# A change to a kernel

A Trainium2 kernel in raw Bass. Each change is traced through the code before it is run; then its result is given, and at the end why.

## The inputs

From the reference program:

~~~python
D_MODEL = 2048
BATCH = 1
SEQ = 256
DEPTH = 1
ATTN_HEAD_DIM = 64
D_ATTN = D_MODEL // 2
N_ATTN_HEADS = D_ATTN // ATTN_HEAD_DIM
ROT_DIM = ATTN_HEAD_DIM // 4
ROPE_THETA = 500000.0
DILATED_PATTERNS = ((128, 1), (512, 4), (2048, 16))
ATTN_BLOCK = 128
SSM_HEAD_DIM = 64
D_SSM = D_MODEL // 2
N_SSM_HEADS = D_SSM // SSM_HEAD_DIM
SSM_GROUPS = 4
SSM_STATE = 128
CONV_WIDTH = 4
SSD_CHUNK = 128
D_CONV = D_SSM + 2 * SSM_GROUPS * SSM_STATE
DT_MIN = 1e-3
DT_MAX = 1e-1
D_MIX = D_ATTN + D_SSM
D_IN = 3 * D_ATTN + D_SSM + D_CONV + N_SSM_HEADS
N_MEM = 256
N_CROSS_HEADS = 4
CROSS_HEAD_DIM = 128
D_CROSS = N_CROSS_HEADS * CROSS_HEAD_DIM
D_FF = 4 * D_MODEL
EPS = 1e-6
D_RNN = D_MODEL
RNN_BLOCKS = 16
RNN_BLOCK = D_RNN // RNN_BLOCKS
RNN_CONV = 4
LRU_C = 8.0
HEAD_DIM = 128
N_HEADS = D_MODEL // HEAD_DIM
N_KV_HEADS = 4
GROUP = N_HEADS // N_KV_HEADS
IDX_HEADS = 16
IDX_DIM = 64
TOPK_MAX = 256
Q_BLOCK = 128
ROPE_FRAC = 4
FFN_CONV = 3
LN_EPS = 1e-5
D_IN_2 = sum(SPLITS)
def setup_inputs(seed=0):
    out = dict(first_inputs(seed))
    for name, value in second_inputs(seed + 1).items():
        if name != "x":
            out[name + "_2"] = value
    return out
def setup_inputs(seed=0):
    import zlib
    import numpy as np
    out = dict(_drawn_inputs(seed))
    spreads = {}
    factors = {'g_cross': 6.183, 'g_mem': 4.419, 'g_cq': 4.916, 'g_ck': 6.498}
    for name, (base, spread) in spreads.items():
        noise = np.random.default_rng([zlib.crc32(name.encode()), seed]).standard_normal(out[name].shape)
        drawn = base * np.exp(spread * noise) if base else spread * noise
        out[name] = jnp.asarray(drawn.astype(out[name].dtype))
    for name, factor in factors.items():
        out[name] = (out[name] * factor).astype(out[name].dtype)
    return out
~~~

## The kernel

This version passes the check below. Parts that the changes do not touch are left out, as marked.

~~~python
from contextlib import ExitStack
import numpy as np
import concourse.bass as bass
from concourse import mybir
F32 = mybir.dt.float32
F32R = mybir.dt.float32r
I32 = mybir.dt.int32
ALU = mybir.AluOpType
ACT = mybir.ActivationFunctionType
AX_X = mybir.AxisListType.X
RAW = 5
RING = 4
# ... lines 13 to 33 left out
def col_layout():
    names = [("conv_w", 64), ("conv_b", 16), ("lru_ba", 16), ("lru_bi", 16), ("ffn_wg", 132), ("ffn_bg", 44),
# ... lines 36 to 38 left out
             ("ln1_b", 16), ("ffn_wu", 132), ("ffn_bu", 44), ("ln2_g", 16), ("ln2_b", 16)]
# ... lines 40 to 44 left out
NORM_PAIRS = (8, 4, 8, 8, 8)
NORM_ROW = (0, 1, 2, 3, 0)
SHARED = {
    "hn_scale": "qk_scale", "hn_rs": "qk_rs", "hn_gain": "qk_gain", "lam_x": "dt_x", "lam_one": "dt_one",
    "lam_end": "dt_end", "xr_taps": "xbc_taps", "gr_poly": "xs_mul", "gr_gelu": "cb_mask", "gr_mul": "z_scale",
    "rn_mul": "z_silu", "at_mul": "ssd_mask", "mg_lo": "ms_lo", "up_sq": "ssd_out", "up_lo": "xbc_silu",
# ... lines 51 to 60 stand in the diff
    out = []
    def add(job, c, n):
        for k in range(n):
            out.append((job, c, k, n))
    for c in range(4):
        add("xbc", c, 8)
# ... lines 67 to 90 left out
    for r, (c0, n) in enumerate(ROUNDS):
        for c in range(c0, c0 + n):
            add("w_gate2", c, 8)
            add("w_lin2", c, 8)
        for c in range(4):
            add("w_down2", 4 * r + c, 2 * n)
# ... lines 97 to 102 stand in the diff
         "ssm_spread", "qk_sum", "qk_spread", "qk_rot", "sm_qk", "sm_tr", "sm_av", "hn_sum", "hn_spread", "qi_rot",
         "kw_pe", "ix_qk", "lru_pe", "ln_mean", "ln_mrow", "ln_s1", "ln_s2", "ln_rows"}
class Bufs:
    def __init__(self, n, slots, wait):
        self.n, self.wait, self.load, self.booked, self.of, self.over = n, wait, [0] * slots, [], {}, {}
    def span(self, take, give):
        return range(take, max(give + self.wait, take + 1))
    def book(self, key, take, give, step, count):
        for t in self.span(take, give):
            self.load[t] += 1
            assert self.load[t] <= self.n, key
        self.booked.append((take, give, key, step, count))
# ... lines 115 to 121 left out
class Plan:
    def __init__(self):
# ... lines 124 to 135 left out
        self.high_at, self.low_at = {}, {}
        new = self.first["w_gate2", 0]
        for g in range(4, len(self.grans)):
            high = {new + 2: self.slot[new - 1] + 2, new + 3: self.slot[new - 1] + 3}
            low = {new + 2: self.slot[new - 1] + 2, new + 3: self.slot[new - 1] + 4}
            low.update((n, self.slot[n - 1]) for n in range(new + 4, new + 9))
# ... lines 142 to 148 stand in the diff
    def count(self, job, c=0):
        return self.last[job, c] + 1
    def put(self, step, unit, slot):
        assert self.latest.get(step, 0) <= slot < self.slots, (step, unit, slot)
        self.latest[step] = slot
        self.count_of[step] = self.count_of.get(step, 0) + 1
        self.due.setdefault(step, {}).setdefault(slot, []).append(unit)
    def chain(self, t, unit, steps, *bufs, apart=()):
        off = [0]
        for one, two in zip(steps, steps[1:]):
            off.append(off[-1] + (two not in ON_PE or one in ON_PE or two in apart))
        t = max([t] + [self.latest.get(step, 0) - o for step, o in zip(steps, off)])
        at = [(pool, key, off[steps.index(take)], steps.index(give)) for pool, key, take, give in bufs]
# ... lines 162 to 165 left out
        for pool, key, a, i in at:
            pool.book(key, t + a, t + off[i], steps[i], self.count_of[steps[i]])
# ... lines 168 to 176 left out
    def __call__(self, step, slot):
        return self.due.get(step, {}).get(slot, ())
def norm_steps(P, n, sq):
    acc, add = None, 0
    for u, t in enumerate(sq):
        t = max(t, P.latest.get(f"norm_sq{n}", 0))
# ... lines 183 to 188 left out
        else:
            was, add = add, max(t, add) + 1
            P.put(f"norm_add{n}", u, add)
            P.T.book(("norm", n, u), t, add, f"norm_add{n}", u)
# ... lines 193 to 195 left out
    end = P.chain(add + 2, n, ("norm_sum", "norm_rs", "norm_spread", "norm_row"),
                  (P.B, ("norm", n), "norm_sum", "norm_row"))
    for s in range(acc, add + 1):
        P.T.load[s] -= 1
    P.T.book(("norm", n, 0), acc, [t for t, x in P.due["norm_sum"].items() if n in x][0], "norm_sum", n + 1)
# ... lines 201 to 203 left out
def head_steps(P, u, t):
# ... lines 205 to 209 left out
    for H in heads(u):
        bufs += [(P.P, ("sm", H), "sm_max", "sm_tr"), (P.T, ("sm", H), "sm_copy", "sm_av"),
                 (P.B, ("sm_qk", H), "sm_qk", "sm_exp" if cross else "sm_max"),
                 (P.B, ("sm_tr", H), "sm_tr", "sm_copy"),
                 (P.B, ("sm_av", H), "sm_av", "co_l" if cross else "sm_out")]
    return P.chain(t, u, steps, *bufs, apart=("sm_tr",) if 4 <= u < 8 else ())
def ln_steps(P, l, job, c0, add, u0):
    e = [P.end(job, c0 + c) for c in range(4)]
    t = P.chain(e[0] + 3, l, ("ln_mean", "ln_mu", "ln_mrow", "ln_shiftrow"),
                (P.B, ("ln_mean", l), "ln_mean", "ln_shiftrow"))
# ... lines 220 to 223 left out
    for u in range(8):
# ... lines 225 to 227 left out
        if 1 <= u < 6:
            acc = max(acc, sq[u]) + 1
            P.put("ln_acc", (l, u), acc)
            P.T.book(("ln_sq", l, u), sq[u], acc, "ln_acc", 6 * l + u)
# ... lines 232 to 235 left out
    late = max(s1 + 1, sq[7] + 1)
    P.put("ln_s1", l, s1)
    P.T.book(("ln_x", l), one, s1, "ln_s1", l + 1)
    P.T.book(("ln_sq", l, 0), sq[0], s1, "ln_s1", l + 1)
    for u in (6, 7):
        P.T.book(("ln_sq", l, u), sq[u], late, "ln_s2", l + 1)
# ... lines 242 to 247 stand in the diff
        P.put("ln_y", (l, u), t)
        if l == 0:
            P.put("ln_hi", u, t)
            P.put("ln_lo", u, t)
        P.put("ln_fin", (l, u), end)
        P.T.book(("ln_y", l, u), t, end, "ln_fin", 8 * l + u + 1)
def make_plan():
    P = Plan()
    E, T, B = P.end, P.T, P.B
# ... lines 257 to 265 left out
    acs = P.chain(E("dt") + 1, 0, ("dt_copy", "dt_rows", "dt_x", "dt_exp", "dt_one", "dt_ln", "dt_end", "dt_sums",
                                   "dt_acs"),
                  (T, ("dt",), "dt_copy", "dt_rows"), (B, ("dt_rows",), "dt_rows", "dt_x"),
                  (B, ("dt_sums",), "dt_sums", "dt_acs"))
# ... lines 270 to 274 left out
    P.chain(E("z", 1) - 4, 0, ("rope_angle", "rope_sin", "rope_sin_act", "rope_cos", "rope_cos_act"),
            (T, ("rope",), "rope_angle", "rope_cos_act"))
    for j in range(8):
        t = E("qkqk"[j // 2], j // 4) + 1 + j % 2
        rope.append(P.chain(t, j, ("qk_scale", "qk_sq", "qk_sum", "qk_rs", "qk_wide", "qk_spread", "qk_gain", "qk_rot",
                                   "qk_rope"),
                            (T, ("qk", j), "qk_sq", "qk_rope"), (B, ("qk", j), "qk_sum", "qk_rope")))
# ... lines 282 to 284 left out
    for g in range(4):
        P.chain(conv + 1 + g, g, ("cb_pe", "cb_mask"), (B, ("cb", g), "cb_pe", "cb_mask"))
        xs = P.chain(max(acs, conv + 1) + g, g, ("xs_pe", "xs_mul"), (B, ("xs", g), "xs_pe", "xs_mul"))
    t = max(xs + 1, z0 + 1)
    for u in range(8):
        t = max(t, (z0, z0 + 1, z - 1, z)[u // 2] + 1)
        bufs = [(B, ("ssd_spread", u), "ssd_spread", "ssd_exp"), (T, ("ssd", u), "ssd_out", "ssd_out")]
        for h in (2 * u, 2 * u + 1):
            bufs += [(P.P, ("ssd", h), "ssd_exp", "ssd_y"), (B, ("ssd_y", h), "ssd_y", "ssd_out")]
        t = P.chain(t, u, ("ssd_spread", "ssd_exp", "ssd_mask", "ssd_y", "ssd_out"), *bufs) - 1
        if u % 2:
            ssm = P.chain(t + 4, u // 2, ("ssm_sq", "ssm_sum", "ssm_rs", "ssm_spread", "ssm_gain"),
                          (T, ("ssm", u // 2), "ssm_sq", "ssm_sum"), (B, ("ssm", u // 2), "ssm_sum", "ssm_gain"))
# ... lines 298 to 320 left out
    for u in range(4):
        P.chain(E(("w_ck", "w_cq")[u // 2]) + 1 + u % 2, u,
                ("hn_scale", "hn_sq", "hn_sum", "hn_rs", "hn_spread", "hn_gain"),
                (T, ("hn", u), "hn_sq", "hn_sum"), (B, ("hn", u), "hn_sum", "hn_gain"))
    for b in range(2):
        P.put("cv_copy", b, E("w_cv") + 1)
    for h in range(4):
        head_steps(P, 8 + h, P.latest["hn_gain"] + 1)
# ... lines 329 to 344 left out
    for u in range(4):
        qi = P.chain(E("qi", u // 2) + 1 + u % 2, u, ("qi_copy", "qi_rot", "qi_rope"),
# ... lines 347 to 390 left out
        P.chain(max([s for s, x in P.due["at_mul"].items() if u in x][0], P.slot[P.first["att", 3] + u]) + 1, u,
                ("mg_hi", "mg_lo"))
# ... lines 393 to 406 left out
class Signals:
    def __init__(self, nc, ctx, plan):
        self.nc, self.ctx, self.plan, self.sems = nc, ctx, plan, {}
    def __getitem__(self, step):
        while step in SHARED:
            step = SHARED[step]
        if step not in self.sems:
            self.sems[step] = self.ctx.enter_context(self.nc.semaphore("s_" + step))
# ... lines 415 to 424 left out
    def wait_ge(self, sem, value):
        if self.seen.get(sem.name, 0) < value:
            self.seen[sem.name] = value
            self.e.wait_ge(sem, value)
# ... lines 429 to 437 left out
def two(x):
    return x.rearrange("p (a t) -> p a t", a=2)
def flat(x):
    return x.rearrange("p a t -> p (a t)")
def twice(x):
    return x.unsqueeze(1).to_broadcast([128, 2, 256])
def f32(x):
    return x.bitcast(F32)
def program(nc, A):
    CL, CN = cst_layout()
    VL, VN = col_layout()
    P = make_plan()
    ctx = ExitStack()
    with ctx:
# ... lines 452 to 457 left out
        stat = sb("stat", [128, 24])
        xT = sb("xT", [128, 16, 256])
# ... lines 460 to 463 left out
        rb = sb("rb", [128, 4, 256])
# ... lines 465 to 513 left out
        def V(name, i=0, n=1):
            a, _ = VL[name]
            return cols[:, a + i:a + i + n]
# ... lines 517 to 520 left out
        def T(*key):
            return Ts[P.T.of[key]]
        def S(*key):
            return ps[4 + P.B.of[key]]
# ... lines 525 to 532 left out
        def free_S(on, *key):
            if P.B.over[key]:
                on.wait_ge(*s(*P.B.over[key]))
# ... lines 536 to 605 left out
        def sync(e):
# ... lines 607 to 614 left out
            for f in range(2, 16, 2):
                e.dma_start(xT[:, f:f + 2, :], A["xT"][:, f:f + 2, :]).then_inc(s[f"x{f // 2}"], 16)
                if f // 2 < RAW:
                    load(f // 2)
            def lru_load(n):
                if n >= 4:
                    on.wait_ge(*s("lru_pe", n - 3))
                e.dma_start(lw[:, n % 4, :, :], A["lru"][n]).then_inc(s[f"lw{n % 4}"], 16)
            for t in range(P.slots):
# ... lines 624 to 648 left out
                for l, u in P("ln_fin", t):
                    if l == 1:
                        on.wait_ge(*s("ln_fin", 8 + u + 1))
                        e.dma_start(A["out"][:, 2 * u:2 * u + 2, :], xT[:, 2 * u:2 * u + 2, :]).then_inc(s["out"], 16)
            on.wait_ge(s["out"], 128)
        def tensor(e):
# ... lines 655 to 660 left out
            def spread(out, col):
                return tr(out, col.to_broadcast([128, 128]))
# ... lines 663 to 668 left out
            def pair_over(job, c):
# ... lines 670 to 705 left out
                elif job == "rnn":
                    on.wait_ge(*s("rn_tanh", 2 * c + 2))
# ... lines 708 to 827 left out
            def dt_rows(_):
# ... lines 829 to 832 left out
                m.then_inc(s["dt_rows"], 1)
# ... lines 834 to 840 left out
            def xs_pe(g):
# ... lines 842 to 848 left out
                m.then_inc(s["xs_pe"], 1)
            def cb_pe(g):
# ... lines 851 to 854 left out
                mm(out[:, 256:384], xbc[:, 8 + g, 128:256], xbc[:, 12 + g, 128:256]).then_inc(s["cb_pe"], 1)
# ... lines 856 to 884 left out
            def qk_sum(j):
# ... lines 886 to 892 left out
                m.then_inc(s["qk_sum"], 1)
            def qk_spread(j):
# ... lines 895 to 900 left out
                m.then_inc(s["qk_spread"], 1)
            def qk_rot(j):
                on.wait_ge(*s("qk_gain", j + 1))
                mm(S("qk", j)[:, :], C("rot64"), pair(*qk_of(j))).then_inc(s["qk_rot"], 1)
# ... lines 905 to 930 left out
            def sm_av(u):
# ... lines 932 to 938 left out
                for H in heads(u):
                    free_S(on, "sm_av", H)
# ... lines 941 to 946 left out
            def hn_sum(u):
                sq = T("hn", u)
                on.wait_ge(*s("hn_sq", u + 1))
                free_S(on, "hn", u)
                for i in range(2):
                    m = token_sums(S("hn", u), 2 * i, sq[:, i * 256:i * 256 + 256], 1, True)
                m.then_inc(s["hn_sum"], 1)
            def hn_spread(u):
                on.wait_ge(*s("hn_rs", u + 1))
                for n in range(4):
                    m = spread(S("hn", u)[:, n * 128:n * 128 + 128], root(5 + u)[:, n:n + 1])
                m.then_inc(s["hn_spread"], 1)
            def qi_rot(u):
                on.wait_ge(*s("qi_copy", u + 1))
                free_S(on, "qi", u)
                mm(S("qi", u)[:, :], C("rot64"), pair(qi, u)).then_inc(s["qi_rot"], 1)
            def kw_pe(_):
                kw, out, to = T("kw"), S("kw_dup"), S("kw_tr")
                on.wait_ge(*s("kw_copy", 1))
                free_S(on, "kw_dup")
                mm(out[:, 0:256], C("dup")[0:64, :], kw[0:64, 0:256])
                mm(out[:, 256:512], C("rotdup")[0:64, :], kw[0:64, 0:256])
                free_S(on, "kw_tr")
                for t in range(2):
                    m = tr(to[:, 80 * t:80 * t + 80], kw[0:80, t * 128:t * 128 + 128], 80)
                m.then_inc(s["kw_pe"], 1)
            def ix_qk(u):
# ... lines 974 to 976 left out
                for h in two_heads:
                    free_S(on, "ix", h)
# ... lines 979 to 983 left out
                m.then_inc(s["ix_qk"], 1)
            def lru_pe(u):
                for n in (2 * u, 2 * u + 1):
# ... lines 987 to 989 left out
                    free_S(on, "lru", n)
                    mm(out[:, 0:256], lw[:, n % 4, 0, :], xr[:, n, :])
                    mm(out[:, 256:512], lw[:, n % 4, 1, :], xr[:, n, :]).then_inc(s["lru_pe"], 1)
            def ln_mean(l):
                on.wait_ge(*(s("add2", 2) if l == 0 else s("add3", 18)))
                free_S(on, "ln_mean", l)
                token_sums(S("ln_mean", l), 0, flat(xT[:, 0:4, :]), 4, True).then_inc(s["ln_mean"], 1)
            def ln_mrow(l):
                on.wait_ge(*s("ln_mu", l + 1))
                for k in range(2):
                    m = spread(S("ln_mean", l)[:, 128 * k:128 * k + 128], stat[:, k:k + 1])
                m.then_inc(s["ln_mrow"], 1)
            def ln_s1(l):
                out = S("ln_s", l)
                on.wait_ge(*s("ln_acc", 6 * l + 6))
                free_S(on, "ln_s", l)
                token_sums(out, 0, T("ln_x", l), 1, True)
                token_sums(out, 2, T("ln_sq", l, 0), 1, False).then_inc(s["ln_s1"], 1)
            def ln_s2(l):
                out = S("ln_s", l)
                for u in (6, 7):
                    on.wait_ge(*(s("add2", u + 1) if l == 0 else s("add3", 17 + u)))
                    token_sums(out, 0, pair(xT, u), 2, False)
# ... lines 1013 to 1016 left out
            def keep_busy(l, n):
                a, out = CL["ident"][0], bank(*(("w_down2", 10) if l else ("w_gate2", 0)), 0)
                for _ in range(n):
                    mm(out[:, 0:256], C("ones"), cst[:, a:a + 256])
            def ln_rows(l):
                on.wait_ge(*s("ln_stat", l + 1))
# ... lines 1023 to 1029 stand in the diff
                mm(ps[0][:, 0:256], small[:, 0:128], small[:, :])
            first_gran()
            for t in range(P.slots):
                if P.at.get(t, 0) > 0:
                    gran(P.at[t])
                if t == 10:
                    on.wait_ge(s["cst"], 16)
# ... lines 1037 to 1046 left out
                for u in P("lru_pe", t):
                    lru_pe(u)
                for u in P("ix_qk", t):
                    ix_qk(u)
                for u in P("kw_pe", t):
                    kw_pe(u)
                for u in P("qi_rot", t):
                    qi_rot(u)
# ... lines 1055 to 1064 left out
                for u in P("hn_spread", t):
                    hn_spread(u)
                for u in P("hn_sum", t):
                    hn_sum(u)
                for u in P("qk_rot", t):
                    qk_rot(u)
                for u in P("qk_spread", t):
                    qk_spread(u)
                for u in P("qk_sum", t):
                    qk_sum(u)
# ... lines 1075 to 1082 left out
                for u in P("xs_pe", t):
                    xs_pe(u)
                for u in P("cb_pe", t):
                    cb_pe(u)
                for u in P("dt_sums", t):
                    dt_sums(u)
                for u in P("dt_rows", t):
                    dt_rows(u)
        def scalar(e):
            on = Waits(e)
            own = Tick(s["act"])
            def fn(out, x, func, **kw):
                return e.activation(out, x, func, **kw)
            def high(g):
# ... lines 1097 to 1099 left out
                fn(spots(WH, g), pieces(g), ACT.Copy).then_inc(s["hi"], 1)
            def gain_high(oh, to, src, gain, f):
                return fn(oh[:, to, :], src[:, f, :], ACT.Copy, scale=V(gain, f))
            def first_hi():
                for i in range(2):
                    on.wait_ge(s["x0" if i else "x0_first"], 16)
                    gain_high(XH, i, xT, "g_mix", i).then_inc(s["x_hi"], 1)
                    on.wait_ge(s["raw0" if i else "raw0_first"], 16)
                    for h in range(2):
                        m = fn(part(slot(WH, 0), i, h), raw_part(i, h), ACT.Copy)
                        m.then_inc(part_done("hi", i, h)[0], 1)
            def x_hi(f):
                on.wait_ge(s[f"x{f // 2}"], 16)
                for n in (f, f + 1):
                    gain_high(XH, n, xT, "g_mix", n).then_inc(s["x_hi"], 1)
            def norm_sq(n, u):
                x = (xT, qT, memT, xT, xT)[n]
# ... lines 1117 to 1130 left out
            def norm_row(n):
                on.wait_ge(*s("norm_spread", n + 1))
                fn(rb[:, NORM_ROW[n], :], S("norm", n)[:, 0:256], ACT.Copy).then_inc(s["norm_row"], 1)
            def xbc_tap(u):
# ... lines 1135 to 1137 left out
                for k in range(2):
                    f = 2 * u + k
                    m = fn(xbc[:, f, :], b[:, 256 * k:256 * k + 256], ACT.Identity, scale=V("conv_w", 48 + f),
                           bias=V("conv_b", f))
# ... lines 1142 to 1145 left out
            def dt_copy(_):
                free_T(on, "dt")
                on.wait_ge(s["gemm"], P.count("dt"))
                fn(T("dt")[0:16, 0:256], bank("dt", 0, 0)[0:16, 0:256], ACT.Copy).then_inc(s["dt_copy"], 1)
# ... lines 1150 to 1156 left out
            def z_tanh(u):
                free_T(on, "z", u)
                on.wait_ge(*s("z_scale", u + 1))
                fn(T("z", u)[:, :], pair(zT, u), ACT.Tanh, scale=0.5).then_inc(s["z_tanh"], 1)
# ... lines 1161 to 1178 left out
            def ms_hi(u):
                on.wait_ge(*s("ssm_gain", 4))
                fn(MH[:, 2 * u:2 * u + 2, :], zT[:, 2 * u:2 * u + 2, :], ACT.Copy).then_inc(s["ms_hi"], 1)
            def rope_sin_act(_):
                on.wait_ge(*s("rope_sin", 1))
                fn(sinA[:, :], sinA[:, :], ACT.Sin).then_inc(s["rope_sin_act"], 1)
            def rope_cos_act(_):
                on.wait_ge(*s("rope_cos", 1))
                fn(cosA[:, :], cosA[:, :], ACT.Sin).then_inc(s["rope_cos_act"], 1)
# ... lines 1188 to 1191 left out
            def qk_wide(j):
                on.wait_ge(*s("qk_rs", j + 1))
                fn(T("qk", j)[:, :].rearrange("p (c d) -> p c d", d=64),
                   root(5 + j % 4)[:, 0:8].unsqueeze(2).to_broadcast([128, 8, 64]), ACT.Copy).then_inc(s["qk_wide"], 1)
            def v_copy(u):
                c, t = u // 2, u % 2
                on.wait_ge(s["gemm"], P.count("v", c))
                fn(vR[:, t, c * 512:c * 512 + 512], bank("v", c, t)[:, :], ACT.Copy,
                   scale=rcol[:, t:t + 1]).then_inc(s["v_copy"], 1)
            def sm_exp(u):
                _, bias, sums, _ = sm_root(u)
# ... lines 1203 to 1230 left out
            def ca_hi(u):
# ... lines 1232 to 1234 left out
                gain_high(XH, (2 * u + 9) % 16, xT, "g_cross", 2 * u + 1).then_inc(s["ca_hi"], 1)
# ... lines 1236 to 1244 left out
            def cv_copy(t):
                on.wait_ge(s["gemm"], P.count("w_cv"))
                fn(cv[:, t, :], bank("w_cv", 0, t)[:, :], ACT.Copy, scale=rcol[:, 4 + t:5 + t]).then_inc(s["cv_copy"], 1)
            def ml_hi(u):
                on.wait_ge(*s("addc", u + 1))
                gain_high(XH, 2 * u, xT, "g_mlp", 2 * u)
                gain_high(XH, 2 * u + 1, xT, "g_mlp", 2 * u + 1).then_inc(s["ml_hi"], 1)
# ... lines 1252 to 1255 left out
            def up_hi(u):
# ... lines 1257 to 1259 left out
                fn(AH2[:, f:f + 2, :], two(T("up", u)), ACT.Copy).then_inc(s["up_hi"], 1)
            def x3_hi(u):
                on.wait_ge(s["gemm"], P.count("w_up", 15))
                on.wait_ge(*s("dn", 25 + u))
                fn(XH[:, 2 * u:2 * u + 2, :], xT[:, 2 * u:2 * u + 2, :], ACT.Copy).then_inc(s["x3_hi"], 1)
# ... lines 1265 to 1270 left out
            def qi_copy(u):
                on.wait_ge(s["gemm"], P.count("qi", u // 2))
                fn(pair(qi, u), bank("qi", u // 2, u % 2)[:, :], ACT.Copy).then_inc(s["qi_copy"], 1)
            def kw_copy(_):
                free_T(on, "kw")
                on.wait_ge(s["gemm"], P.count("kiwi"))
                fn(T("kw")[0:80, 0:256], bank("kiwi", 0, 0)[0:80, 0:256], ACT.Copy).then_inc(s["kw_copy"], 1)
            def kw_wi(_):
                on.wait_ge(*s("kw_pe", 1))
                x = S("kw_tr")[:, 0:160].rearrange("p (a n) -> p a n", a=2)[:, :, 64:80]
                fn(wi[:, :].rearrange("p (a n) -> p a n", a=2), x, ACT.Copy, scale=0.25).then_inc(s["kw_wi"], 1)
            def ix_relu(u):
                on.wait_ge(*s("ix_qk", u + 1))
                for h in (2 * u, 2 * u + 1):
                    free_T(on, "ix", h)
                    m = fn(T("ix", h)[:, 0:384], S("ix", h)[:, 0:384], ACT.Relu, scale=0.125)
                m.then_inc(s["ix_relu"], 1)
            def v2_copy(t):
                on.wait_ge(s["gemm"], P.count("v2"))
                fn(v2[:, t, :], bank("v2", 0, t)[:, :], ACT.Copy).then_inc(s["v2_copy"], 1)
            def xr_tap(u):
                b = bank("xr", u // 2, u % 2)
                on.wait_ge(s["gemm"], P.count("xr", u // 2))
                for k in range(2):
                    f = 2 * u + k
                    m = fn(xr[:, f, :], b[:, 256 * k:256 * k + 256], ACT.Identity, scale=V("rnn_w", 48 + f),
                           bias=V("rnn_b", f))
                m.then_inc(s["xr_tap"], 1)
            def lru_tanh(u):
                for n in (2 * u, 2 * u + 1):
                    y, x = T("lru_g", n), S("lru", n)
                    free_T(on, "lru_g", n)
                    on.wait_ge(*s("lru_pe", n + 1))
                    fn(y[:, 0:256], x[:, 0:256], ACT.Tanh, scale=0.5, bias=V("lru_ba", n))
                    m = fn(y[:, 256:512], x[:, 256:512], ACT.Tanh, scale=0.5, bias=V("lru_bi", n))
                m.then_inc(s["lru_tanh"], 1)
            def lru_exp(u):
# ... lines 1308 to 1311 left out
                for n in (2 * u, 2 * u + 1):
                    a, y = T("lru_g", n), T("lru_y", n)
                    fn(a[:, 0:256], y[:, 0:256], ACT.Exp, scale=2.0)
                    m = fn(y[:, 0:256], y[:, 0:256], ACT.Exp)
                m.then_inc(s["lru_exp"], 1)
            def lru_sqrt(u):
                on.wait_ge(*s("lru_m", u + 1))
                for n in (2 * u, 2 * u + 1):
                    y = T("lru_y", n)
                    m = fn(y[:, 256:512], y[:, 256:512], ACT.Sqrt, scale=-0.25)
                m.then_inc(s["lru_sqrt"], 1)
# ... lines 1323 to 1326 left out
            def gr_tanh(u):
                b = T("gr", u)
                on.wait_ge(*s("gr_poly", u + 1))
                fn(b[:, :], b[:, :], ACT.Tanh, scale=float(np.sqrt(2.0 / np.pi))).then_inc(s["gr_tanh"], 1)
            def rn_tanh(u):
                free_T(on, "rn", u)
                on.wait_ge(s["gemm"], P.count("rnn", u // 2))
                fn(T("rn", u)[:, :], bank("rnn", u // 2, u % 2)[:, :], ACT.Tanh, scale=0.5).then_inc(s["rn_tanh"], 1)
            def at_tanh(u):
                free_T(on, "at", u)
                on.wait_ge(s["gemm"], P.count("att", u // 2))
                fn(T("at", u)[:, :], bank("att", u // 2, u % 2)[:, :], ACT.Tanh, scale=0.5).then_inc(s["at_tanh"], 1)
            def mg_hi(u):
                on.wait_ge(s["gemm"], P.first["att", 3] + u + 1)
                on.wait_ge(*s("at_mul", u + 1))
                fn(XH[:, 2 * u:2 * u + 2, :], xr[:, 2 * u:2 * u + 2, :], ACT.Copy, scale=0.5).then_inc(s["mg_hi"], 1)
            def ln_shiftrow(l):
                on.wait_ge(*s("ln_mrow", l + 1))
                fn(rb[:, 2, :], S("ln_mean", l)[:, 0:256], ACT.Copy).then_inc(s["ln_shiftrow"], 1)
            def ln_sq(l, u):
# ... lines 1347 to 1349 left out
                fn(T("ln_sq", l, u)[:, :], pair(xT, u), ACT.Square).then_inc(s["ln_sq"], 1)
            def ln_hi(u):
                y = T("ln_y", 0, u)
                on.wait_ge(s["gemm"], P.count("w_out2", 3))
                for n in range(2):
                    f = 2 * u + n
                    on.wait_ge(*s("ln_y", f + 1))
# ... lines 1357 to 1362 stand in the diff
                    f = 2 * u + n
                    on.wait_ge(*s("ln_y", 16 * l + f + 1))
                    m = fn(xT[:, f, :], y[:, 256 * n:256 * n + 256], ACT.Identity, bias=V(("ln1_b", "ln2_b")[l], f))
                m.then_inc(s["ln_fin"], 1)
            def gt_tap(u):
                x, y = bank("w_gate2", u // 2, u % 2), T("gt", u)
                free_T(on, "gt", u)
                on.wait_ge(s["gemm"], P.count("w_gate2", u // 2))
                for k in range(2):
                    f = 2 * u + k
                    m = fn(y[:, 256 * k:256 * k + 256], x[:, 256 * k:256 * k + 256], ACT.Identity,
                           scale=V("ffn_wg", 88 + f), bias=V("ffn_bg", f))
                m.then_inc(s["gt_tap"], 1)
# ... lines 1376 to 1379 left out
            def mu_tap(u):
# ... lines 1381 to 1383 left out
                for k in range(2):
                    f = 2 * u + k
                    m = fn(y[:, 256 * k:256 * k + 256], x[:, 256 * k:256 * k + 256], ACT.Identity,
                           scale=V("ffn_wu", 88 + f), bias=V("ffn_bu", f))
                m.then_inc(s["mu_tap"], 1)
            def mu_hi(u):
# ... lines 1390 to 1394 left out
                fn(AH4[:, f:f + 2, :], two(T("mu", u)), ACT.Copy).then_inc(s["mu_hi"], 1)
            e.dma_start(xT[:, 0, :], A["xT"][:, 0, :]).then_inc(s["x0_first"], 16)
            e.dma_start(xT[:, 1, :], A["xT"][:, 1, :]).then_inc(s["x0"], 16)
            on.wait_ge(s["zero"], 1)
            fn(stat[:, 0:1], small[:, 0:1], ACT.Copy)
# ... lines 1400 to 1404 left out
            for t in range(P.slots):
# ... lines 1406 to 1409 left out
                for u in P("ln_hi", t):
                    ln_hi(u)
                for l, u in P("ln_fin", t):
                    ln_fin(l, u)
# ... lines 1414 to 1423 left out
                for u in P("gt_tap", t):
                    gt_tap(u)
                for u in P("mg_hi", t):
                    mg_hi(u)
                for u in P("at_tanh", t):
                    at_tanh(u)
                for u in P("rn_tanh", t):
                    rn_tanh(u)
# ... lines 1432 to 1435 left out
                for u in P("xr_tap", t):
                    xr_tap(u)
                for u in P("lru_sqrt", t):
                    lru_sqrt(u)
# ... lines 1440 to 1445 left out
                for u in P("ix_relu", t):
                    ix_relu(u)
# ... lines 1448 to 1489 left out
                for u in P("rope_cos_act", t):
                    rope_cos_act(u)
                for u in P("rope_sin_act", t):
                    rope_sin_act(u)
# ... lines 1494 to 1514 left out
        def gpsimd(e):
# ... lines 1516 to 1528 left out
            def ln_acc(l, u):
# ... lines 1530 to 1532 left out
                if u == 6:
                    add(x[:, 0:256], x[:, 0:256], x[:, 256:512])
                    add(q[:, 0:256], q[:, 0:256], q[:, 256:512]).then_inc(s["ln_acc"], 1)
                    return
                on.wait_ge(*s("ln_sq", 8 * l + u + 1))
                if u == 1:
# ... lines 1539 to 1544 stand in the diff
                    for u in P(f"norm_add{n}", t):
# ... lines 1546 to 1551 stand in the diff
            def tt(out, a, b, op):
                return e.tensor_tensor(out, a, b, op)
            def ts(out, a, s1, s2, op0, op1=None):
                if op1 is None:
                    return e.tensor_scalar(out, a, s1, None, op0)
                return e.tensor_scalar(out, a, s1, s2, op0, op1)
# ... lines 1558 to 1562 left out
            def gain_low(oh, ol, to, src, gain, f):
                return stt(ol[:, to, :], src[:, f, :], V(gain, f), f32(oh[:, to, :]), ALU.mult, ALU.subtract)
            def pair_low(oh, ol, f, src):
                return tt(ol[:, f:f + 2, :], src, f32(oh[:, f:f + 2, :]), ALU.subtract)
            def first_lo():
                for i in range(2):
                    on.wait_ge(s["x_hi"], i + 1)
                    gain_low(XH, XL, i, xT, "g_mix", i).then_inc(s["x_lo"], 1)
# ... lines 1571 to 1574 left out
            def x_lo(f):
                for n in (f, f + 1):
                    on.wait_ge(s["x_hi"], n + 1)
                    gain_low(XH, XL, n, xT, "g_mix", n).then_inc(s["x_lo"], 1)
# ... lines 1579 to 1583 left out
            def rsqrt(out, src, n, scale, eps):
                v, q = root(0)[:, 0:n], root(0)[:, 8:8 + n]
                ts(v, src, scale, eps, ALU.mult, ALU.add).then_inc(*own.up())
# ... lines 1587 to 1624 left out
            def xbc_scale(u):
# ... lines 1626 to 1628 left out
                tt(two(T("xbc", u)), two(bank("xbc", u // 2, u % 2)), twice(rb[:, 0, :]), ALU.mult).then_inc(s["xbc_scale"], 1)
            def xbc_taps(u):
                on.wait_ge(*s("xbc_tap", u + 1))
                taps = [[V("conv_w", w * 16 + 2 * u + k) for w in range(4)] for k in range(2)]
# ... lines 1633 to 1650 left out
            def dt_x(_):
                x = dts[:, 0, :]
                on.wait_ge(*s("dt_rows", 1))
# ... lines 1654 to 1677 left out
            def xs_mul(g):
                on.wait_ge(*s("xs_pe", g + 1))
# ... lines 1680 to 1685 left out
            def cb_mask(g):
                a = CL["tri"][0]
                on.wait_ge(*s("cb_pe", g + 1))
                tt(cbm[:, g, :], S("cb", g)[:, 0:384], cst[:, a:a + 384], ALU.mult).then_inc(s["cb_mask"], 1)
            def z_scale(u):
                on.wait_ge(s["gemm"], P.count("z", u // 2))
                tt(zT[:, 2 * u:2 * u + 2, :], two(bank("z", u // 2, u % 2)), twice(rb[:, 0, :]), ALU.mult).then_inc(
# ... lines 1693 to 1763 left out
            def qk_rs(j):
                on.wait_ge(*s("qk_sum", j + 1))
                rsqrt(root(5 + j % 4)[:, 0:8], S("qk", j)[:, 0:8], 8, 1.0 / 64, EPS).then_inc(s["qk_rs"], 1)
            def qk_gain(j):
                x = pair(*qk_of(j))
                on.wait_ge(*s("qk_spread", j + 1))
                stt(x, x, V(("g_q", "g_k")[j // 2 % 2]), S("qk", j)[:, :], ALU.mult, ALU.mult).then_inc(s["qk_gain"], 1)
            def rotate(x, p, b, turned, cos, sin):
                x = x[:, 2 * p:2 * p + 2, :]
                tt(two(b), two(turned), twice(sin), ALU.mult)
                tt(x, x, twice(cos), ALU.mult).then_inc(*own.up())
                on.wait_ge(*own.now)
                return tt(x, x, two(b), ALU.add)
            def qk_rope(j):
                x, p = qk_of(j)
                on.wait_ge(*s("qk_rot", j + 1))
                on.wait_ge(*s("rope_sin_act", 1))
                on.wait_ge(*s("rope_cos_act", 1))
                rotate(x, p, T("qk", j), S("qk", j), cosA[:, :], sinA[:, :]).then_inc(s["qk_rope"], 1)
            def sm_max(u):
                most, bias, _, _ = sm_root(u)
# ... lines 1785 to 1799 left out
                ts(bias, most, -head_scale(H), None, ALU.mult).then_inc(s["sm_max"], 1)
# ... lines 1801 to 1818 left out
            def adds(u):
                on.wait_ge(s["gemm"], P.count("w_out_s", u // 2))
                tt(pair(xT, u), pair(xT, u), bank("w_out_s", u // 2, u % 2)[:, :], ALU.add).then_inc(s["adds"], 1)
            def add_scaled(u, b, x, row):
                tt(two(b), two(x), twice(row), ALU.mult).then_inc(*own.up())
                on.wait_ge(*own.now)
                return tt(pair(xT, u), pair(xT, u), b[:, :], ALU.add)
            def adda(u):
# ... lines 1827 to 1829 left out
                add_scaled(u, T("adda", u), bank("w_out_a", u // 2, u % 2), rb[:, 1, :]).then_inc(s["adda"], 1)
            def ca_lo(u):
                on.wait_ge(*s("ca_hi", u + 1))
                gain_low(XH, XL, (2 * u + 8) % 16, xT, "g_cross", 2 * u)
                gain_low(XH, XL, (2 * u + 9) % 16, xT, "g_cross", 2 * u + 1).then_inc(s["ca_lo"], 1)
# ... lines 1835 to 1838 left out
            def hn_scale(u):
# ... lines 1840 to 1843 left out
                tt(x[:, 2 * p:2 * p + 2, :], two(bank(job, 0, p)), twice(rb[:, n, :]), ALU.mult).then_inc(s["hn_scale"], 1)
            def hn_rs(u):
                on.wait_ge(*s("hn_sum", u + 1))
                rsqrt(root(5 + u)[:, 0:4], S("hn", u)[:, 0:4], 4, 1.0 / 128, EPS).then_inc(s["hn_rs"], 1)
            def hn_gain(u):
                x = pair((ck, cq)[u // 2], u % 2)
                on.wait_ge(*s("hn_spread", u + 1))
                stt(x, x, V(("g_ck", "g_cq")[u // 2]), S("hn", u)[:, :], ALU.mult, ALU.mult).then_inc(s["hn_gain"], 1)
            def addc(u):
                on.wait_ge(s["gemm"], P.count("w_co", u // 2))
                tt(pair(xT, u), pair(xT, u), bank("w_co", u // 2, u % 2)[:, :], ALU.add).then_inc(s["addc"], 1)
            def ml_lo(u):
                on.wait_ge(*s("ml_hi", u + 1))
                gain_low(XH, XL, 2 * u, xT, "g_mlp", 2 * u)
                gain_low(XH, XL, 2 * u + 1, xT, "g_mlp", 2 * u + 1).then_inc(s["ml_lo"], 1)
# ... lines 1859 to 1862 left out
            def up_lo(u):
                on.wait_ge(*s("up_hi", u + 1))
                pair_low(AH2, AL2, 2 * (u % 8), two(T("up", u))).then_inc(s["up_lo"], 1)
            def dn(u):
# ... lines 1867 to 1869 left out
                add_scaled(u % 8, T("dn", u), bank("w_down", u // 2, u % 2), rb[:, 0, :]).then_inc(s["dn"], 1)
            def x3_lo(u):
                on.wait_ge(*s("x3_hi", u + 1))
                pair_low(XH, XL, 2 * u, xT[:, 2 * u:2 * u + 2, :]).then_inc(s["x3_lo"], 1)
            def lam_x(_):
                on.wait_ge(*s("mem_lo", 8))
                ts(sps[:, 0, :], V("lru_lam", 0, 16), -1.0, None, ALU.mult).then_inc(*own.up())
# ... lines 1877 to 1889 left out
            def qi_rope(u):
                free_T(on, "qi", u)
                on.wait_ge(s["tab"], 16)
                on.wait_ge(*s("qi_rot", u + 1))
                rotate(qi, u, T("qi", u), S("qi", u), tab[:, 2, :], tab[:, 3, :]).then_inc(s["qi_rope"], 1)
            def kw_ki(_):
                b, x = T("kw"), S("kw_dup")
                on.wait_ge(s["tab"], 16)
                on.wait_ge(*s("kw_pe", 1))
# ... lines 1899 to 1902 left out
            rows = ((0, 128), (128, 384))
            def ix_acc(u):
                on.wait_ge(*s("ix_relu", u + 1))
# ... lines 1906 to 1939 left out
            def rq(u):
# ... lines 1941 to 1947 left out
                tt(to, y, twice(tab[:, 0, :]), ALU.mult).then_inc(*own.up())
                on.wait_ge(*own.now)
                tt(to[0:64, :, :], to[0:64, :, :], b[0:64, :, :], ALU.add).then_inc(s["rq"], 1)
            def xr_taps(u):
                on.wait_ge(*s("xr_tap", u + 1))
                taps = [[V("rnn_w", w * 16 + 2 * u + k) for w in range(4)] for k in range(2)]
# ... lines 1954 to 1970 left out
            def lru_scan(u):
                on.wait_ge(*s("lru_sqrt", u + 1))
# ... lines 1973 to 1994 left out
            def rn_mul(u):
                on.wait_ge(*s("rn_tanh", u + 1))
# ... lines 1997 to 2006 left out
            def mg_lo(u):
                on.wait_ge(*s("mg_hi", u + 1))
                stt(XL[:, 2 * u:2 * u + 2, :], xr[:, 2 * u:2 * u + 2, :], 0.5, f32(XH[:, 2 * u:2 * u + 2, :]), ALU.mult,
                    ALU.subtract).then_inc(s["mg_lo"], 1)
            def ln_mu(l):
                on.wait_ge(*s("ln_mean", l + 1))
                ts(stat[:, 0:2], S("ln_mean", l)[:, 0:2], 1.0 / 512, None, ALU.mult).then_inc(s["ln_mu"], 1)
            def ln_shift(l, u):
                x = xT[:, 2 * u:2 * u + 2, :]
                on.wait_ge(*s("ln_shiftrow", l + 1))
                if u < 2 or l == 1:
                    m = tt(x, x, twice(rb[:, 2, :]), ALU.subtract)
                else:
                    m = stt(x, x, ALPHA, twice(rb[:, 2, :]), ALU.mult, ALU.subtract)
                m.then_inc(s["ln_shift"], 1)
            def add2(u):
                x, b = pair(xT, u), bank("w_out2", u // 2, u % 2)[:, :]
# ... lines 2024 to 2033 left out
            def ln_stat(l):
                x = S("ln_s", l)
                d, v, rs, m, q = (stat[:, 4 + 2 * n:6 + 2 * n] for n in range(5))
# ... lines 2037 to 2041 left out
                for k in range(2):
                    stt(v[:, k:k + 1], d[:, k:k + 1], q[:, k:k + 1], m[:, k:k + 1], ALU.mult, ALU.add).then_inc(*own.up())
                root_of(rs, v, q).then_inc(*own.up())
                on.wait_ge(*own.now)
                tt(m, d, rs, ALU.mult).then_inc(s["ln_stat"], 1)
            def ln_y(l, u):
# ... lines 2048 to 2053 stand in the diff
                    stt(y[n], xT[:, f, :], V(g, f), rows[:, 0:256], ALU.mult, ALU.mult).then_inc(*own.up())
                    done.append(own.now)
                for n in range(2):
                    f = 2 * u + n
                    on.wait_ge(*done[n])
                    stt(y[n], rows[:, 256:512], V(g, f), y[n], ALU.mult, ALU.add).then_inc(s["ln_y"], 1)
            def ln_lo(u):
                y = halves_of(T("ln_y", 0, u))
                for n in range(2):
                    f = 2 * u + n
                    on.wait_ge(*s("ln_hi", f + 1))
                    m = stt(XL[:, f, :], y[n], V("ln1_b", f), f32(XH[:, f, :]), ALU.add, ALU.subtract)
                    m.then_inc(s["ln_lo"], 1)
            def gt_taps(u):
                on.wait_ge(*s("gt_tap", u + 1))
                taps = [[V("ffn_wg", w * 44 + 2 * u + k) for w in range(3)] for k in range(2)]
# ... lines 2070 to 2074 left out
            def mu_taps(u):
                on.wait_ge(*s("mu_tap", u + 1))
                taps = [[V("ffn_wu", w * 44 + 2 * u + k) for w in range(3)] for k in range(2)]
# ... lines 2078 to 2083 left out
            def mu_lo(u):
                on.wait_ge(*s("mu_hi", u + 1))
                pair_low(AH4, AL4, 2 * (u - 2 * ROUNDS[u // 8][0]), two(T("mu", u))).then_inc(s["mu_lo"], 1)
            def add3(u):
                x, b = pair(xT, u % 8), bank("w_down2", u // 2, u % 2)[:, :]
# ... lines 2089 to 2092 left out
                if u < 8:
                    on.wait_ge(*s("ln_fin", u + 1))
# ... lines 2095 to 2105 left out
            for t in range(P.slots):
# ... lines 2107 to 2112 left out
                for l, u in P("ln_y", t):
                    ln_y(l, u)
# ... lines 2115 to 2321 left out
def kernel(**inputs):
# ... lines 2323 to 2325 left out
    I = {k: np.asarray(v) for k, v in inputs.items()}
# ... lines 2327 to 2350 left out
    VL, _ = col_layout()
# ... lines 2352 to 2378 left out
~~~

## The check

Each version is built for the chip and then run in the instruction-level simulator with its race detector on. The run must end, and the outputs must be finite and agree with the reference within bounds. A version can fail by a data race, a semaphore race, a deadlock, NaN or inf, wrong values, a read of memory that it has not written, or a refusal by the build. The simulator fills memory that was never written with NaN and refuses most reads of bytes that still belong to an earlier tile.

## Change 1, to the kernel above

~~~diff
--- before.py
+++ after.py
@@ -51,10 +51,11 @@
     "dn": "xbc_scale", "qi_rope": "qk_rope", "kw_ki": "dt_acs", "rq": "ssm_gain", "lru_la": "ssm_rs",
     "lru_m": "rope_angle", "lru_scan": "rope_sin", "tk_start": "rope_cos", "gt_taps": "xr_taps", "ln_lo": "mg_lo",
     "add3": "dn",
+    "ln_sub": "zero",
     "hn_sq": "qk_sq", "lam_exp": "dt_exp", "lam_ln": "dt_ln", "xr_tap": "xbc_tap", "up_relu": "xbc_tanh",
     "up_hi": "z_tanh", "gr_sq": "ssd_exp", "gr_tanh": "ssm_sq", "rn_tanh": "ms_hi", "at_tanh": "qk_wide",
-    "gt_tap": "xr_tap", "ln_hi": "rn_tanh", "ix_relu": "rope_sin_act", "lru_sqrt": "rope_cos_act",
-    "hn_sum": "qk_sum", "hn_spread": "qk_spread", "qi_rot": "qk_rot", "kw_pe": "dt_rows", "ix_qk": "cb_pe",
+    "gt_tap": "xr_tap", "ln_hi": "rn_tanh", "ix_relu": "rope_sin_act", "lru_sqrt": "rope_cos_act", "ln_meanrow": "mg_hi",
+    "hn_sum": "qk_sum", "hn_spread": "qk_spread", "ln_meanrow_pe": "xs_pe", "qi_rot": "qk_rot", "kw_pe": "dt_rows", "ix_qk": "cb_pe",
 }
 ROUNDS = [(0, 4), (4, 4), (8, 3)]
 def granules():
@@ -97,6 +98,7 @@
     return out
 KIWI = ((0, 12), (12, 4))
 PAUSE = {("w_co", 0, 0): 9, ("w_co", 0, 1): 1, ("w_gate2", 0, 0): 5}
+LAST_ON_POOL = (0, 2, 3, 5, 6)
 TAIL = 18
 GELU_WAIT = (4, 4, 2, 2, 0, 0, 0, 0)
 ON_PE = {"norm_sum", "dt_rows", "dt_sums", "cb_pe", "xs_pe", "ssd_spread", "ssd_y", "ssm_sum",
@@ -142,7 +144,7 @@
             self.high_at.setdefault(high.get(g, self.slot[g - 3]), []).append(g)
             self.low_at.setdefault(low.get(g, self.slot[g - 2]), []).append(g)
         self.chunks = list(self.first)
-        self.due, self.latest, self.count_of = {}, {}, {}
+        self.due, self.latest, self.count_of = {}, {}, {"zero": 1}
         self.T, self.P, self.B = Bufs(NT, self.slots, 1), Bufs(NP, self.slots, 1), Bufs(NB, self.slots, 0)
     def end(self, job, c=0):
         return self.slot[self.last[job, c]]
@@ -242,6 +244,8 @@
     for i, step in enumerate(("ln_s2", "ln_stat", "ln_rows")):
         P.put(step, l, late + i)
     P.B.book(("ln_s", l), s1, late + 10, "ln_y", 16 * l + 16)
+    if l:
+        P.B.book(("ln_mean2",), late + 2, late + 5, "ln_fin", 9)
     for u in range(8):
         t = late + 3 + u
         end = t + 1 if l else t + 3
@@ -1023,7 +1027,12 @@
                 for n, c in enumerate((8, 9, 10, 11)):
                     m = spread(S("ln_s", l)[:, 128 * n:128 * n + 128], stat[:, c:c + 1])
                 m.then_inc(s["ln_rows"], 1)
-                if l == 0:
+                if l:
+                    free_S(on, "ln_mean2")
+                    for k in range(2):
+                        m = spread(S("ln_mean2")[:, 128 * k:128 * k + 128], stat[:, 10 + k:11 + k])
+                    m.then_inc(s["ln_meanrow_pe"], 1)
+                else:
                     keep_busy(l, 3)
             on.wait_ge(s["zero"], 1)
             for _ in range(4):
@@ -1357,6 +1366,16 @@
                     fn(XH[:, f, :], y[:, 256 * n:256 * n + 256], ACT.Identity, bias=V("ln1_b", f)).then_inc(s["ln_hi"], 1)
             def ln_fin(l, u):
                 y = T("ln_y", l, u)
+                if l and u == 0:
+                    on.wait_ge(*s("ln_meanrow_pe", 1))
+                    fn(rb[:, 3, :], S("ln_mean2")[:, 0:256], ACT.Copy).then_inc(s["ln_meanrow"], 1)
+                if l and u in LAST_ON_POOL:
+                    on.wait_ge(*s("ln_sub", LAST_ON_POOL.index(u) + 1))
+                    for n in range(2):
+                        f = 2 * u + n
+                        m = fn(xT[:, f, :], y[:, 256 * n:256 * n + 256], ACT.Identity, scale=V("ln2_g", f), bias=V("ln2_b", f))
+                    m.then_inc(s["ln_fin"], 1)
+                    return
                 if l == 0:
                     on.wait_ge(*s("ln_lo", 2 * u + 2))
                 for n in range(2):
@@ -1539,6 +1558,11 @@
                     free_T(on, "ln_x", l)
                 add(x[:, :], pair(xT, 0) if u == 1 else x[:, :], pair(xT, u))
                 add(q[:, :], q[:, :], T("ln_sq", l, u)[:, :]).then_inc(s["ln_acc"], 1)
+            def ln_sub(u):
+                y = two(T("ln_y", 1, u))
+                on.wait_ge(*s("ln_meanrow", 1))
+                on.wait_ge(*s("ln_y", 16 + 2 * u + 2))
+                e.tensor_tensor(y, y, twice(rb[:, 3, :]), ALU.add).then_inc(s["ln_sub"], 1)
             e.memset(small[:, :], 0.0).then_inc(s["zero"], 1)
             for t in range(P.slots):
                 for n in range(5):
@@ -1546,6 +1570,9 @@
                         norm_add(n, u)
                 for l, u in P("ln_acc", t):
                     ln_acc(l, u)
+                for l, u in P("ln_y", t):
+                    if l and u in LAST_ON_POOL:
+                        ln_sub(u)
         def vector(e):
             on = Waits(e)
             own = Tick(s["dve"])
@@ -2048,6 +2075,9 @@
                 g, rows, y = ("ln1_g", "ln2_g")[l], S("ln_s", l), halves_of(T("ln_y", l, u))
                 free_T(on, "ln_y", l, u)
                 on.wait_ge(*s("ln_rows", l + 1))
+                if l and u in LAST_ON_POOL:
+                    tt(two(T("ln_y", l, u)), xT[:, 2 * u:2 * u + 2, :], twice(rows[:, 0:256]), ALU.mult).then_inc(s["ln_y"], 2)
+                    return
                 done = []
                 for n in range(2):
                     f = 2 * u + n
~~~

### Trace

1. The diff, in order.
 - `SHARED`: `ln_sub` goes on the `zero` semaphore, `ln_meanrow` on `mg_hi`, `ln_meanrow_pe` on `xs_pe`.
 - `LAST_ON_POOL = (0, 2, 3, 5, 6)`.
 - `count_of` starts as `{"zero": 1}`.
 - `ln_steps`: for l=1, bank key `("ln_mean2",)` is booked from late+2 to late+5, released by `ln_fin` 9.
 - PE `ln_rows`: for l=1, two spreads of `stat[:, 10:12]` into that bank; l=0 keeps `keep_busy`.
 - ACT `ln_fin`: at (1,0) the bank is copied to `rb[:, 3, :]`; for listed u, Identity with scale `ln2_g` and bias `ln2_b`.
 - Pool: new `ln_sub`, adding `rb[:, 3, :]` into the `ln_y` tile.
 - DVE `ln_y`: for listed u, one multiply by the first half of `rows`, with an increment of 2.

2. Arithmetic. In `ln_stat`, `stat[:, 4 + 2 * n:6 + 2 * n]` gives d=4:6, v=6:8, rs=8:10, m=10:12, q=12:14. `ln_rows` spreads columns 8, 9, 10, 11, so `rows[:, 0:256]` is rs and `rows[:, 256:512]` is m = d*rs. The old result is x*g*rs + m*g, then + b. The new one is x*rs, then + m, then g*(...) + b. Columns `10 + k` for k=0,1 are exactly m for the two token halves. The values agree up to rounding, and the sign is right: `ALU.add` matches the old add of m despite the name `ln_sub`.

3. Do the shared semaphores offset correctly? `__call__` of `Signals` is left out. Printed waits such as `s("hn_sum", u + 1)` on `qk_sum` work only if the counts of the step shared with are added.
 - `xs_pe`: four puts (g=0..3), four increments, so `ln_meanrow_pe` 1 is value 5. No other entry of `SHARED` maps to `xs_pe`.
 - `mg_hi`: one put per u, one increment in each `mg_hi(u)`. The surrounding loop line is left out, but `XH[:, 2 * u:2 * u + 2, :]` over 16 columns makes eight units, so `ln_meanrow` 1 is 9. Nothing else shares it.
 - `zero`: the memset increments it once and is never put in the plan; the seeded `"zero": 1` covers that. `ln_sub` values are 2, 3, 4, 5, 6, for u=0, 2, 3, 5, 6 through `LAST_ON_POOL.index(u) + 1`.

4. Can a wait be met by the wrong increment? All increments of `xs_pe` come from PE, of `mg_hi` from ACT and of `zero` from Pool, so each semaphore has a single issuing engine. PE matmuls complete in program order, and the ACT queue is strict FIFO. For Pool, ACT's wait for `ln_sub` k sits between productions: u=0 needs 2, and that is the second increment Pool ever issues on `zero`. The early waits `on.wait_ge(s["zero"], 1)` can be met only by the memset, since `ln_sub` depends on all later work.

5. Does `ln_y` count right? At l=0 it reaches 16. At l=1: u=0 adds 2 (18); u=1 adds 1 and 1 (19, 20); u=2 gives 22, u=3 24; u=4 25 and 26; u=5 28, u=6 30; u=7 31 and 32. Pool waits `16 + 2 * u + 2`: 18, 22, 24, 28, 30. ACT for u=1, 4, 7 waits 19/20, 25/26, 31/32. Every target falls on its own producer. The Trainium skill's overview lists compute semaphores as stepping by 1; is 2 refused? The language description says only that they "can increment by 1", and nothing printed rejects another amount. Some residual doubt stays here.

6. The bank. `span(late+2, late+5)` covers late+2..late+4; PE writes at late+2, and ACT reads in `ln_fin(1,0)` at t+1 = late+4. Does it fit? At the tail the printed bookings there are `("ln_s", 1)` and this one, and `ps[4 + ...]` has room for up to four. `ln_mean` for l=1 is released at `ln_shiftrow`, earlier. The slot range is inside the list, since `ln_s` is already booked up to late+10. `free_S(on, "ln_mean2")` looks up key `("ln_mean2",)`, the key booked. Its previous owner gave the bank back in an earlier slot, so no wait points forward.

7. PSUM collisions. The skill's PSUM page makes two engines in one bank and quadrant an error even for two reads. Here DVE reads `ln_s` while ACT reads `ln_mean2`, a separate bank, and PE writes `ln_mean2` while DVE may already read `ln_s`. ACT's read follows PE's write through `on.wait_ge(*s("ln_meanrow_pe", 1))`, whose increment is on the second spread. `keep_busy` targets a gemm bank, apart from these.

8. Is `rb[:, 3, :]` free? `NORM_ROW` gives row 3 to norm 3 (the first cross norm on xT). Its reader among printed lines is `hn_scale` through `rb[:, n, :]`, with n assigned on a left-out line. The new write sits behind ACT → PE → `ln_stat` on DVE, and ACT consumed `hn_scale` results in `hn_sq` long before. Row 2 serves `ln_shiftrow`, untouched.

9. Pool's operands: `y = two(T("ln_y", 1, u))` is SBUF [128,2,256], and `twice(rb[:, 3, :])` is an SBUF broadcast of that shape. Neither is PSUM, which Pool cannot reach. Who writes them? `rb` row 3: ACT, closed by `ln_meanrow` 9. `y`: DVE, closed by the `ln_y` wait of step 5. The in-place add keeps partitions within each Q7 core, so no core crossing arises.

10. DVE's multiply takes SBUF xT plus PSUM `rows`: one PSUM input, legal. `on.wait_ge(*s("ln_rows", l + 1))` still stands in front, and `free_T` too. The removed own-waits ordered the second `stt` over `y[n]`; here only one instruction writes `y`, so none is owed. xT for u=6,7 was consumed by `ln_s2` after `add3`, ahead of `ln_stat`.

11. ACT overwrites xT in `ln_fin(1,u)`: the DVE read of xT must be done. ACT waits `ln_sub` of this u, Pool waited `ln_y` of this u, so it is. `ln_fin` is incremented once in the branch before `return`, so the total stays 16; sync's `8 + u + 1` and 128 on `out` hold. The next user of the tile waits on `ln_fin`, which covers Pool's access too.

12. Deadlock? ACT at (1,0): waits PE, copies the row, signals `ln_meanrow`, then waits Pool. Pool needs that signal, already issued, and `ln_y` 18 from DVE. DVE needs `ln_rows` and an older tile. PE needs `ln_stat` and an older bank. Pool's list order 0, 2, 3, 5, 6 equals DVE's and ACT's order. At u=6: DVE 30, Pool `zero` 6, ACT wait 6. No cycle.

13. Weighing: every printed access is ordered, and the algebra holds. The riskiest new access is Pool's read of `rb[:, 3, :]` beside the fresh ACT copy, closed by `on.wait_ge(*s("ln_meanrow", 1))`. What remains open is the unprinted `Signals` offset and the increment of 2. The forecast is a pass.

Verdict before the run: it passes the check (chance of passing: 87 in 100).

### Result

The version passed the check. It also gave the right result on a Trainium2 chip.

## Why change 1 passed

A near version failed with a data race:

~~~text
PsumBankConflict: PSUM bank conflict (core 0): PE WRITE(ps6) and the earlier Activation READ(ps6) both use PSUM bank 6, partitions 0-31, and nothing orders them: the earlier instruction is Activation instruction #1719 and engine PE is only synchronized with Activation instructions through #1718.
Prior Instruction I-30415 : ACT Activation out=[dt.float32@rb_set+768:[[1024, 128], [1, 256]]] in=[dt.float32@ps6_set:[[512, 128], [1, 256]], 0, 1, 0] func=ActivationFunctionType.Copy  update:S[s_mg_hi]++1
[cut]
~~~

From that version to this one:

~~~diff
--- before.py
+++ after.py
@@ -56,5 +56,5 @@
     "up_hi": "z_tanh", "gr_sq": "ssd_exp", "gr_tanh": "ssm_sq", "rn_tanh": "ms_hi", "at_tanh": "qk_wide",
     "gt_tap": "xr_tap", "ln_hi": "rn_tanh", "ix_relu": "rope_sin_act", "lru_sqrt": "rope_cos_act", "ln_meanrow": "mg_hi",
-    "hn_sum": "qk_sum", "hn_spread": "qk_spread", "ln_meanrow_pe": "lru_pe", "qi_rot": "qk_rot", "kw_pe": "dt_rows", "ix_qk": "cb_pe",
+    "hn_sum": "qk_sum", "hn_spread": "qk_spread", "ln_meanrow_pe": "xs_pe", "qi_rot": "qk_rot", "kw_pe": "dt_rows", "ix_qk": "cb_pe",
 }
 ROUNDS = [(0, 4), (4, 4), (8, 3)]
~~~

The weakest place is the aliased wait `on.wait_ge(*s("ln_meanrow_pe", 1))`, which must hold ACT's copy of `ln_mean2` until PE's second spread. An alias works only if the step it is stacked on increments as many times as `count_of` counts for it: once per planned put, or the seeded 1 of `zero`. `"ln_meanrow_pe": "xs_pe"` keeps that rule: four groups, and one `m.then_inc(s["xs_pe"], 1)` outside any loop in each call, so the target is 4 + 1 = 5 and only the spread supplies it. This rule comes from the code; the line that adds the offset is left out.

The near version used `"ln_meanrow_pe": "lru_pe"`. The plan counts `lru_pe` by u, eight units, but `lru_pe` increments inside `for n in (2 * u, 2 * u + 1)`, sixteen times. The target, likely 8 + 1 = 9, was met long before, so the copy did not wait. The message fits: the "earlier Activation READ(ps6)" writes `rb_set+768` (row 3 of `rb`) and updates `s_mg_hi`, so it is the `ln_meanrow` copy; it ran ahead of the "PE WRITE(ps6)". That write is likely the `ln_mean2` spread, since the message does not name PE's instruction.

The trace in hindsight. The forecast was right. Step 3 decided it: `xs_pe` has four puts and four increments, so the copy waits for 5; step 7 used that wait to order PE and ACT. The trace did not compare this with `lru_pe`, where sixteen increments stand against eight units.

Step 10 says "here only one instruction writes `y`". Two do: DVE's multiply and Pool's in-place add, ordered by the `ln_y` wait; DVE alone owes no own-wait.

Steps 3 and 6 rested on left-out lines, the `Signals` offset and the bank's previous owner; step 8 also, for the readers of `rb` row 3. The simulator pass settles that the build accepts `then_inc(s["ln_y"], 2)` and that the targets suffice there; the chip run gave the right result.

To carry over. When a new step is stacked on an old step's semaphore, compare the old step's planned puts with its actual increments, counting any `then_inc` inside a loop, because surplus increments meet the new wait early.
